# A change to a kernel

A Trainium2 kernel in raw Bass. Each change is traced through the code before it is run; then its result is given, and at the end why.

## The inputs

From the reference program:

~~~python
D_MODEL = 2048
BATCH = 1
SEQ = 256
DEPTH = 1
N_MIXERS = 3
EPS = 1e-6
PLE_DIM = 256
D_FF = -(-8 * D_MODEL // (3 * 256)) * 256
SB_HEAD_DIM = 128
SB_HEADS = D_MODEL // SB_HEAD_DIM
Q_BLOCK = 128
S5_GROUP = 16
S5_GROUPS = D_MODEL // S5_GROUP
S5_STATE = 64
S5_CHUNK = 128
ML_HEADS = 8
ML_QK_DIM = D_MODEL // ML_HEADS // 2
ML_V_DIM = D_MODEL // ML_HEADS
ML_NQK = ML_HEADS * ML_QK_DIM
ML_IN = 2 * ML_NQK + 2 * D_MODEL + 2 * ML_HEADS
ML_CHUNK = 128
N_SB = (DEPTH + 2) // N_MIXERS
N_S5 = (DEPTH + 1) // N_MIXERS
N_ML = DEPTH // N_MIXERS
kernel_name = "hybrid_sb_s5_mlstm_trunk"
_drawn_inputs = setup_inputs
def setup_inputs(seed: int = 0) -> dict:
    key = jax.random.key(seed)
    ks = iter(jax.random.split(key, 40))
    def nrm(shape, scale):
        return jax.random.normal(next(ks), shape, jnp.float32) * scale
    D = D_MODEL
    G, P, GS = S5_GROUPS, S5_STATE, S5_GROUP
    n_idx = jnp.arange(P, dtype=jnp.float32)
    f_bias = jnp.linspace(3.0, 6.0, ML_HEADS, dtype=jnp.float32)
    return {
        "x": nrm((BATCH, SEQ, D), 1.0),
        "p": nrm((DEPTH, BATCH, SEQ, PLE_DIM), 1.0),
        "norm_mix": 1.0 + nrm((DEPTH, D), 0.02),
        "norm_ffn": 1.0 + nrm((DEPTH, D), 0.02),
        "sb_w_in": nrm((N_SB, D, 3 * D), D ** -0.5),
        "sb_q_gain": 1.0 + nrm((N_SB, SB_HEAD_DIM), 0.02),
        "sb_k_gain": 1.0 + nrm((N_SB, SB_HEAD_DIM), 0.02),
        "sb_w_out": nrm((N_SB, D, D), D ** -0.5),
        "s5_w_in": nrm((N_S5, D, D), D ** -0.5),
        "s5_lam_re": -0.5 * jnp.exp(nrm((N_S5, G, P), 0.05)),
        "s5_lam_im": math.pi * n_idx + nrm((N_S5, G, P), 0.05),
        "s5_log_dt": jax.random.uniform(next(ks), (N_S5, G), jnp.float32, math.log(1e-3), math.log(1e-1)),
        "s5_b_re": nrm((N_S5, G, P, GS), (2 * GS) ** -0.5),
        "s5_b_im": nrm((N_S5, G, P, GS), (2 * GS) ** -0.5),
        "s5_c_re": nrm((N_S5, G, GS, P), (2 * P) ** -0.5),
        "s5_c_im": nrm((N_S5, G, GS, P), (2 * P) ** -0.5),
        "s5_d": nrm((N_S5, G, GS), 1.0),
        "s5_w_glu": nrm((N_S5, D, D), D ** -0.5),
        "s5_w_out": nrm((N_S5, D, D), D ** -0.5),
        "ml_w_in": nrm((N_ML, D, ML_IN), D ** -0.5),
        "ml_gate_bias": jnp.concatenate([jnp.zeros((ML_HEADS,), jnp.float32), f_bias])[None, :] + nrm((N_ML, 2 * ML_HEADS), 0.1),
        "ml_head_gain": 1.0 + nrm((N_ML, ML_HEADS, ML_V_DIM), 0.02),
        "ml_w_out": nrm((N_ML, D, D), D ** -0.5),
        "ffn_w_gate": nrm((DEPTH, D, D_FF), D ** -0.5),
        "ffn_w_up": nrm((DEPTH, D, D_FF), D ** -0.5),
        "ffn_w_down": nrm((DEPTH, D_FF, D), D_FF ** -0.5),
        "ple_norm": 1.0 + nrm((DEPTH, D), 0.02),
        "ple_w_gate": nrm((DEPTH, D, D), D ** -0.5),
        "ple_w_proj": nrm((DEPTH, PLE_DIM, D), PLE_DIM ** -0.5),
    }
def setup_inputs(seed=0):
    import zlib
    import numpy as np
    out = dict(_drawn_inputs(seed))
    spreads = {}
    factors = {'norm_mix': 4.145, 'norm_ffn': 4.869, 'sb_q_gain': 8.0, 'sb_k_gain': 8.0, 'ple_norm': 8.0}
    for name, (base, spread) in spreads.items():
        noise = np.random.default_rng([zlib.crc32(name.encode()), seed]).standard_normal(out[name].shape)
        drawn = base * np.exp(spread * noise) if base else spread * noise
        out[name] = __import__('jax').numpy.asarray(drawn.astype(out[name].dtype))
    for name, factor in factors.items():
        out[name] = (out[name] * factor).astype(out[name].dtype)
    return out
~~~

## The kernel

This version passes the check below. Parts that the changes do not touch are left out, as marked.

~~~python
import itertools
from contextlib import ExitStack
import numpy as np
import concourse.bass as bass
from concourse import mybir
F32 = mybir.dt.float32
F32R = mybir.dt.float32r
ACT = mybir.ActivationFunctionType
ALU = mybir.AluOpType
AX_X = mybir.AxisListType.X
P = 128
NT = 512
# ... lines 13 to 17 left out
def trunk(nc, x_in, p_in, g_mix, g_ffn, w_in, g_q, g_k, w_o, w_gate, w_up, w_down, g_ple, w_pg, w_pp, out):
    _, SEQ, D = x_in.shape
    TB = SEQ // P
    KD = D // P
    FF = w_gate.shape[1]
# ... lines 23 to 25 left out
    HEADS = D // HD
    HG = NT // HD
    GROUPS = HEADS // HG
    XN = D // NT
    FN = FF // NT
    CB = NT // P
    assert TB == 2 and HD == P and D % NT == 0 and FF % NT == 0 and KP == 2 and KD == 16 and HG == 4
    D_UNITS = [[2 * i, 2 * i + 1] for i in range(KD // 2)]
    F_UNITS = ([[2 * i, 2 * i + 1] for i in range(6)] + [[c] for c in range(12, 16)]
               + [[2 * i, 2 * i + 1] for i in range(8, KF // 2)])
    G_UNITS = [[2 * i, 2 * i + 1] for i in range(5)] + [[c] for c in range(10, KD)]
    DU, FU, EU = len(D_UNITS), len(F_UNITS), len(G_UNITS) + 1
    AU = 3 * DU
    CU = 2 * DU
    B_HEAD = [(t, D_UNITS[u]) for t in range(2) for u in range(6)] + [(t, D_UNITS[u]) for t in range(2) for u in (6, 7)]
    BH = len(B_HEAD)
    B_END = [B_HEAD.index((t, D_UNITS[7])) for t in range(2)]
    assert all(n % RING == 0 for n in (AU, CU, FU, EU, BH, DU))
    A0 = 0
    B0 = A0 + GROUPS * AU
    B2 = B0 + BH
    C0 = B2 + (XN - 2) * DU
    D0 = C0 + FN * CU
    E0 = D0 + XN * FU
    TA, TBO = 0, 3 * GROUPS
    TC = TBO + XN
    TD = TC + 2 * FN
# ... lines 53 to 73 stand in the diff
        def row(name, shape, dt=F32, where=ctx):
            return where.enter_context(nc.sbuf_tensor(name, shape, dt, align_bytes=ROW))
        def sem(name):
            return ctx.enter_context(nc.semaphore(name))
        x = row("x", [P, TB, D])
        xT = [row("xT_hi", [P, KD, SEQ], F32R), row("xT_lo", [P, KD, SEQ], F32R)]
        pT = [row("pT_hi", [P, KP, SEQ], F32R), row("pT_lo", [P, KP, SEQ], F32R)]
        raw = row("raw", [P, RING, 2, NT])
        w_parts = [row("w_hi", [P, RING, 2, NT], F32R), row("w_lo", [P, RING, 2, NT], F32R)]
        stage = row("stage", [P, TB, NT])
        ident = row("ident", [P, P])
        junk = sb("junk", [P, NT])
        early = sb("early", [P, 1])
        gains = sb("gains", [P, 3 * KD + 2])
        MIX, FFN, PLE, QG, KG = 0, KD, 2 * KD, 3 * KD, 3 * KD + 1
# ... lines 89 to 99 left out
        with ExitStack() as attention:
            def at(name, shape, dt=F32):
                return sb(name, shape, dt, attention)
            def at_row(name, shape, dt=F32):
                return row(name, shape, dt, attention)
            oT = [at_row("oT_hi", [P, HEADS, SEQ], F32R), at_row("oT_lo", [P, HEADS, SEQ], F32R)]
            normed = at_row("normed", [P, TB, NT])
            qT = [at_row("qT_hi", [P, HG, SEQ], F32R), at_row("qT_lo", [P, HG, SEQ], F32R)]
            kT = [at_row("kT_hi", [P, HG, SEQ], F32R), at_row("kT_lo", [P, HG, SEQ], F32R)]
# ... lines 109 to 116 left out
            mix_rows = at_row("mix_rows", [KD, P])
            gain_rows = at_row("gain_rows", [2 * KD + 2, P])
            squares = at("squares", [P, TB, NT])
            softplus = at("softplus", [P, 3 * P])
            neg_log_1m = at("neg_log_1m", [P, 3 * P])
# ... lines 122 to 128 stand in the diff
        T = [ctx.enter_context(nc.psum_tensor(f"T{i}", [P, 2, SEQ], F32)) for i in range(2)]
        O = T[1]
        landed = [sem(f"landed{s}") for s in range(RING)]
        hi_ready = sem("hi_ready")
        lo_ready = sem("lo_ready")
        unit_used = sem("unit_used")
        half_done = sem("half_done")
        acc_free = [[sem(f"acc_free{i}{tb}") for tb in range(TB)] for i in range(2)]
# ... lines 137 to 140 left out
        zeroed = sem("zeroed")
        consts_ready = sem("consts_ready")
        parts_ready = sem("parts_ready")
        gains_turned = sem("gains_turned")
        gains_ready = sem("gains_ready")
# ... lines 146 to 154 stand in the diff
        squares_ready = sem("squares_ready")
        head_ssq_ready = sem("head_ssq_ready")
        head_scale_ready = sem("head_scale_ready")
        z_ready = sem("z_ready")
        act_step = sem("act_step")
# ... lines 160 to 177 left out
        def left(eng, pair, tiles):
            for tb in range(TB):
                eng.wait_ge(acc_free[pair][tb], tiles)
        def rounds_of_set(k):
            return SETS0_T0 + k + 1, SETS0_T1 + k + 1
# ... lines 183 to 186 left out
        def _(sp):
            def load(U, u, blocks, columns):
                n = len(blocks)
                if not isinstance(U, int) or U >= RING:
                    sp.wait_ge(lo_ready, U - RING + 1)
                src = columns[blocks[0] * P:(blocks[0] + n) * P, :].rearrange("(k p) n -> p k n", p=P)
                sp.dma_start(raw[:, slot(u), 0:n, :], src).then_inc(landed[slot(u)], 16)
            def group(g, skip=0):
                for part in range(skip, 3):
                    columns = w_in[:, part * D:(part + 1) * D][:, bass.ts(g, NT)]
                    for u in range(DU):
                        load(A0 + g * AU + part * DU + u, part * DU + u, D_UNITS[u], columns)
# ... lines 199 to 234 left out
        def _(pool):
# ... lines 236 to 248 left out
            def inverse_root(r, ms, n, step):
                t = newton[:, 0:n]
                pool.wait_ge(pool_step, step)
                pool.tensor_tensor(r, ms, minus_half[:, 0:n], ALU.pow).then_inc(pool_step, 1)
                pool.wait_ge(pool_step, step + 1)
                pool.tensor_tensor(t, r, r, ALU.mult).then_inc(pool_step, 1)
                pool.wait_ge(pool_step, step + 2)
                pool.tensor_tensor(t, t, ms, ALU.mult).then_inc(pool_step, 1)
                pool.wait_ge(pool_step, step + 3)
                pool.tensor_scalar(t, t, -0.5, 1.5, ALU.mult, ALU.add).then_inc(pool_step, 1)
                pool.wait_ge(pool_step, step + 4)
                pool.tensor_tensor(r, r, t, ALU.mult).then_inc(pool_step, 1)
            NORM_STEPS = 8
            HEAD_STEPS = 9
            def norm(which, step):
                pool.wait_ge(x_ssq_ready, XN * TB * (which + 1))
                pool.tensor_tensor(pair_sum[:, :, :], x_ssq[:, 0:2, :], x_ssq[:, 2:4, :], ALU.add).then_inc(pool_step, 1)
                pool.wait_ge(pool_step, step + 1)
                pool.tensor_tensor(mean_sq[:, :], pair_sum[:, 0, :], pair_sum[:, 1, :], ALU.add).then_inc(pool_step, 1)
                pool.wait_ge(pool_step, step + 2)
                pool.tensor_scalar(mean_sq[:, :], mean_sq[:, :], 1.0 / D, EPS, ALU.mult, ALU.add).then_inc(pool_step, 1)
                inverse_root(rstd[:, :], mean_sq[:, :], TB, step + 3)
                pool.wait_ge(pool_step, step + 8)
                pool.tensor_tensor(rstd2[:, :], rstd[:, :], rstd[:, :], ALU.mult).then_inc(rstd_ready, 1)
            def head_norm(n, scale, step, pair_before, tiles_before):
                pool.wait_ge(head_ssq_ready, n + 1)
                pool.wait_ge(rstd_ready, 1)
                for tb in range(TB):
                    part = slice(tb * HG, (tb + 1) * HG)
                    pool.tensor_scalar(head_ms[:, part], head_ssq[:, part], rstd2[:, tb:tb + 1], 1.0 / HD,
                                       ALU.mult, ALU.mult).then_inc(pool_step, 1)
                pool.wait_ge(pool_step, step + 2)
                pool.tensor_scalar(head_ms[:, :], head_ms[:, :], EPS, 1.0, ALU.add, ALU.mult).then_inc(pool_step, 1)
                inverse_root(head_r[:, :], head_ms[:, :], HALF_MS, step + 3)
                pool.wait_ge(pool_step, step + 8)
                left(pool, pair_before, tiles_before)
                for tb in range(TB):
                    part = slice(tb * HG, (tb + 1) * HG)
                    last = pool.tensor_scalar(head_scale[:, part], head_r[:, part], rstd[:, tb:tb + 1], scale,
                                              ALU.mult, ALU.mult)
                    last.then_inc(pool_step if tb == 0 else head_scale_ready, 1)
            def store_x(t, pair, tiles):
                left(pool, pair, tiles)
                pool.tensor_copy(x[:, :, bass.ts(t, NT)], stage[:, :, :]).then_inc(x_stored, 1)
# ... lines 293 to 299 left out
            for t in range(XN):
                store_x(t, *B_LEFT[t])
            norm(1, heads_end)
            with nc.Fori(0, XN, engines=[mybir.EngineType.Pool], hint_back_edge=True) as t:
                store_x(t, 0, D_P0 + t + 1)
            norm(2, heads_end + NORM_STEPS)
        @block.scalar
        def _(act):
# ... lines 308 to 310 left out
            def hi(U, u, n):
                act.wait_ge(landed[slot(u)], 16 * (U // RING + 1) if isinstance(U, int) else U * (16 // RING) + 16 - slot(u) * (16 // RING))
                if not isinstance(U, int) or U >= RING:
                    act.wait_ge(unit_used, U - RING + 1)
                act.activation(w_parts[0][:, slot(u), 0:n, :], raw[:, slot(u), 0:n, :], ACT.Copy).then_inc(hi_ready, 1)
            def turn_x(r):
                act.wait_ge(T_ready, r + 1)
                for k in range(2):
                    c = 2 * r + k
                    last = act.activation(xT[0][:, c, :], T[r % 2][:, k, :], ACT.Copy, scale=gains[:, MIX + c:MIX + c + 1])
                last.then_inc(turned_hi, 1)
            def turn_tile(t, gain, k):
                for b in range(2):
                    act.wait_ge(T_ready, SETS0 + 2 * k + b + 1)
                    for i in range(2):
                        c = t * CB + 2 * b + i
# ... lines 327 to 332 stand in the diff
                    act.wait_ge(x_ssq_ready, done * TB + tb)
                    act.activation(junk[:, :], stage[:, tb, :], ACT.Square,
                                   accum_out=x_ssq[:, bass.ds(t, 1), tb:tb + 1].rearrange("p a b -> p (a b)")).then_inc(x_ssq_ready, 1)
            def square_heads(U, tile, n, pair):
                act.wait_ge(head_ssq_ready, n)
                act.wait_ge(half_done, tile + 1)
                act.activation(squares[:, 0, :], acc[pair][0][:, :], ACT.Square)
                act.wait_ge(unit_used, U + 1)
                act.activation(squares[:, 1, :], acc[pair][1][:, :], ACT.Square).then_inc(squares_ready, 1)
            def turn_heads(to, gain, r, pair_of_heads):
                act.wait_ge(T_ready, X_ROUNDS + r + 1)
                act.activation(to[0][:, 2 * pair_of_heads:2 * pair_of_heads + 2, :], T[0][:, :, :], ACT.Copy,
                               scale=gains[:, gain:gain + 1]).then_inc(turned_hi, 1)
            def keep_v(g, U):
                for tb in range(TB):
                    if tb == 0:
                        act.wait_ge(half_done, 3 * g + 3)
                    else:
                        act.wait_ge(unit_used, U + 1)
                    act.activation(v[0][:, tb, :], acc[0][tb][:, :], ACT.Copy, scale=rstd[:, tb:tb + 1]).then_inc(v_hi_ready, 1)
            def softplus_of(h):
# ... lines 354 to 357 left out
                act.activation(softplus[:, :], softplus[:, :], ACT.Exp, scale=-1.0).then_inc(act_step, 1)
                act.wait_ge(act_step, 2 * h + 2)
                act.activation(softplus[:, :], softplus[:, :], ACT.Ln, bias=1.0).then_inc(softplus_ready, 1)
            def weights_of(h, i):
# ... lines 362 to 364 left out
                act.activation(weight_parts[i % 2][0][:, :], weight[i][:, :], ACT.Copy).then_inc(weight_hi_ready, 1)
            def keep_o(h):
                act.wait_ge(o_ready, h + 1)
                act.activation(oT[0][:, bass.ds(h, 1), :].rearrange("p a s -> p (a s)"), O[:, 0, :], ACT.Copy).then_inc(oT_hi_ready, 1)
# ... lines 369 to 376 left out
            def group(g, first=False):
                U0 = A0 + g * AU
                for u in range(AU):
# ... lines 380 to 382 left out
                    hi(U0 + u, u, 2)
                    if first and u == DU:
                        act.wait_ge(T_ready, X_ROUNDS)
                        act.activation(pT[0][:, :, :], T[0][:, :, :], ACT.Copy).then_inc(turned_hi, 1)
# ... lines 387 to 392 left out
                    for part, (to, gain) in enumerate(((qT, QG), (kT, KG))):
                        end = (part + 1) * DU - 1
                        if u == end + 3:
                            square_heads(U0 + end, 3 * g + part, 2 * g + part, part)
                        if u == end + 8:
                            turn_heads(to, gain, 4 * g + 2 * part, 0)
                        if u == min(end + 10, AU - 1):
                            turn_heads(to, gain, 4 * g + 2 * part + 1, 1)
            group(0, first=True)
            with nc.Fori(1, GROUPS, engines=[mybir.EngineType.Activation], hint_back_edge=True) as g:
                group(g)
            for u, (t, blocks) in enumerate(B_HEAD):
                hi(B0 + u, u, len(blocks))
# ... lines 406 to 437 stand in the diff
                        if first:
# ... lines 439 to 445 stand in the diff
                            else:
                                act.wait_ge(unit_used, U0 + DU)
                            act.activation(stage[:, tb, :], acc[0][tb][:, :], ACT.Sigmoid,
                                           scale=rstd[:, tb:tb + 1]).then_inc(sig_ready, 1)
            gate_up(0, first=True)
            with nc.Fori(1, FN, engines=[mybir.EngineType.Activation], hint_back_edge=True) as j:
                gate_up(j)
            def down(n, first=False):
                for u in range(FU):
# ... lines 455 to 464 stand in the diff
            def gate_out(n, U):
                act.wait_ge(rstd_ready, 3)
                act.wait_ge(x_stored, 2 * XN)
                act.wait_ge(T_ready, SETS0 + 2 * E_SET + 2)
                act.wait_ge(x_final, n * TB)
                for tb in range(TB):
                    if tb == 0:
                        act.wait_ge(half_done, TE + 2 * n + 1)
                    else:
                        act.wait_ge(unit_used, U + 1)
                    act.activation(stage[:, tb, :], acc[0][tb][:, :], ACT.Sigmoid,
                                   scale=rstd[:, tb:tb + 1]).then_inc(acc_free[0][tb], 1)
            def store_out(n):
                for tb in range(TB):
                    act.wait_ge(x_final, n * TB + tb + 1)
                    act.dma_start(out[0, tb * P:(tb + 1) * P, :][:, bass.ts(n, NT)],
                                  x[:, tb, bass.ts(n, NT)]).then_inc(out_done, 16)
            def embed(n, first=False):
                U0 = E0 + n * EU
                for u in range(EU):
                    hi(U0 + u, u, len(G_UNITS[u]) if u < EU - 1 else KP)
                    if first and u == 3:
                        square_tile(XN - 1, 0, E_P0, 3 * XN - 1)
                    if first and u == 5:
                        turn_tile(XN - 1, PLE, E_SET)
# ... lines 490 to 496 left out
            gate_out(XN - 1, E0 + XN * EU - 2)
# ... lines 498 to 500 left out
        def _(dve):
            def lo(U, u, n):
                dve.wait_ge(hi_ready, U + 1)
                dve.tensor_tensor(w_parts[1][:, slot(u), 0:n, :], raw[:, slot(u), 0:n, :],
                                  w_parts[0][:, slot(u), 0:n, :].bitcast(F32), ALU.subtract).then_inc(lo_ready, 1)
            def turn_block(c, gain, b, k):
# ... lines 507 to 511 left out
            def turn_tile(t, gain, k):
                for b in range(2):
                    dve.wait_ge(turned_hi, SETS0 + 2 * k + b + 1)
                    turn_block(t * CB + 2 * b, gain, b, 0)
                    turn_block(t * CB + 2 * b + 1, gain, b, 1).then_inc(T_free[b], 1)
# ... lines 517 to 521 left out
            def norm_heads(n, pair, rounds):
                dve.wait_ge(head_scale_ready, n + 1)
                dve.wait_ge(T_ready, X_ROUNDS + rounds)
                for tb in range(TB):
                    factor = head_scale[:, tb * HG:(tb + 1) * HG].unsqueeze(2).broadcast_to([P, HG, HD])
                    dve.tensor_tensor(normed[:, tb, :].rearrange("p (h d) -> p h d", d=HD),
                                      acc[pair][tb][:, :].rearrange("p (h d) -> p h d", d=HD),
                                      factor, ALU.mult).then_inc(acc_free[pair][tb], 1)
            def turn_heads(to, gain, r, pair_of_heads):
                part = slice(2 * pair_of_heads, 2 * pair_of_heads + 2)
                dve.wait_ge(turned_hi, X_ROUNDS + r + 1)
                dve.scalar_tensor_tensor(out=to[1][:, part, :], in0=T[0][:, :, :], scalar=gains[:, gain:gain + 1],
                                         in1=to[0][:, part, :].bitcast(F32), op0=ALU.mult,
                                         op1=ALU.subtract).then_inc(T_free[0], 1)
            def keep_v(g):
                for tb in range(TB):
                    dve.wait_ge(v_hi_ready, TB * g + tb + 1)
                    dve.scalar_tensor_tensor(out=v[1][:, tb, :], in0=acc[0][tb][:, :], scalar=rstd[:, tb:tb + 1],
                                             in1=v[0][:, tb, :].bitcast(F32), op0=ALU.mult,
                                             op1=ALU.subtract).then_inc(acc_free[0][tb], 1)
            def log_terms(h, i):
# ... lines 543 to 547 left out
                dve.scalar_tensor_tensor(out=weight[i][:, :], in0=Z[:, 0:3 * P], scalar=0.0, in1=softplus[:, :],
                                         op0=ALU.min, op1=ALU.subtract).then_inc(z_free, 1)
# ... lines 550 to 552 left out
                dve.tensor_tensor(neg[1][:, :], neg_log_1m[:, :], neg[0][:, :].bitcast(F32),
                                  ALU.subtract).then_inc(neg_lo_ready, 1)
            def exponent(h, i):
                dve.wait_ge(rest_ready, h + 1)
                dve.wait_ge(z_free, h + 1)
                dve.tensor_tensor(weight[i][:, :], weight[i][:, :], R[:, 0:3 * P], ALU.subtract).then_inc(exponent_ready, 1)
            def weights_lo(h, i):
                dve.wait_ge(weight_hi_ready, h + 1)
                parts = weight_parts[i % 2]
                dve.tensor_tensor(parts[1][:, :], weight[i][:, :], parts[0][:, :].bitcast(F32),
                                  ALU.subtract).then_inc(weight_lo_ready, 1)
            def keep_o(h):
                dve.wait_ge(oT_hi_ready, h + 1)
                dve.tensor_tensor(oT[1][:, bass.ds(h, 1), :].rearrange("p a s -> p (a s)"), O[:, 0, :],
                                  oT[0][:, bass.ds(h, 1), :].rearrange("p a s -> p (a s)").bitcast(F32),
                                  ALU.subtract).then_inc(oT_ready, 1)
# ... lines 569 to 578 left out
            def group(g, first=False):
                U0 = A0 + g * AU
                for u in range(AU):
                    if first and u < DU:
                        dve.wait_ge(turned_hi, u + 1)
                        turn_block(2 * u, MIX, u % 2, 0)
                        turn_block(2 * u + 1, MIX, u % 2, 1).then_inc(T_free[u % 2], 1)
                    lo(U0 + u, u, 2)
                    if first and u == DU + 1:
                        dve.wait_ge(gains_turned, 2)
                        dve.tensor_copy(gains[:, KD:], Z[:, KD:3 * KD + 2]).then_inc(gains_ready, 1)
                        dve.wait_ge(gains_ready, 2)
                    if first and u == DU:
                        dve.wait_ge(turned_hi, X_ROUNDS)
                        dve.tensor_tensor(pT[1][:, :, :], T[0][:, :, :], pT[0][:, :, :].bitcast(F32),
                                          ALU.subtract).then_inc(T_free[0], 1)
# ... lines 595 to 600 left out
                    if first and 1 <= u <= DU:
# ... lines 602 to 606 left out
                        dve.tensor_tensor_reduce(junk[:, :], part, part, 1.0, 0.0, ALU.mult, ALU.add,
# ... lines 608 to 612 left out
                    for part, (to, gain) in enumerate(((qT, QG), (kT, KG))):
                        end = (part + 1) * DU - 1
                        if u == end + 3:
                            sum_heads(2 * g + part)
                        if u == end + 6:
                            norm_heads(2 * g + part, part, 4 * g + 2 * part)
                        if u == end + 8:
                            turn_heads(to, gain, 4 * g + 2 * part, 0)
                        if u == min(end + 10, AU - 1):
                            turn_heads(to, gain, 4 * g + 2 * part + 1, 1)
            dve.wait_ge(gains_turned, 1)
            dve.tensor_copy(gains[:, 0:KD], Z[:, 0:KD]).then_inc(gains_ready, 1)
            dve.wait_ge(gains_ready, 1)
            group(0, first=True)
            with nc.Fori(1, GROUPS, engines=[mybir.EngineType.DVE], hint_back_edge=True) as g:
                group(g)
            def add_residual(t, tile, U, pair, k, stores):
                dve.wait_ge(T_ready, SETS0 + 2 * k)
                dve.wait_ge(x_stored, stores)
                dve.wait_ge(x_ssq_ready, (stores + XN) * TB)
                for tb in range(TB):
                    if tb == 0:
                        dve.wait_ge(half_done, tile + 1)
                    else:
                        dve.wait_ge(unit_used, U + 1)
                    dve.tensor_tensor(stage[:, tb, :], acc[pair][tb][:, :], x[:, tb, bass.ts(t, NT)],
                                      ALU.add).then_inc(acc_free[pair][tb], 1)
            for u, (t, blocks) in enumerate(B_HEAD):
                lo(B0 + u, u, len(blocks))
# ... lines 642 to 679 stand in the diff
                    dve.wait_ge(acc_free[0][tb], C_P0 + j + 1)
                    if tb == 0:
                        dve.wait_ge(half_done, TC + 2 * j + 2)
                    else:
                        dve.wait_ge(unit_used, U + 1)
                    dve.tensor_tensor(stage[:, tb, :], stage[:, tb, :], acc[1][tb][:, :], ALU.mult).then_inc(acc_free[1][tb], 1)
            def gate_up(j, first=False):
                U0 = C0 + j * CU
                for u in range(CU):
# ... lines 689 to 699 stand in the diff
                        for tb in range(TB):
                            dve.wait_ge(sig_ready, TB * j + tb + 1)
                            dve.scalar_tensor_tensor(out=stage[:, tb, :], in0=acc[0][tb][:, :], scalar=rstd2[:, tb:tb + 1],
                                                     in1=stage[:, tb, :], op0=ALU.mult, op1=ALU.mult).then_inc(acc_free[0][tb], 1)
            gate_up(0, first=True)
            with nc.Fori(1, FN, engines=[mybir.EngineType.DVE], hint_back_edge=True) as j:
                gate_up(j)
            def down(n, first=False):
                for u in range(FU):
                    lo(D0 + n * FU + u, u, len(F_UNITS[u]))
                    if u == 1:
# ... lines 711 to 721 stand in the diff
            def add_embedding(n, U):
                for tb in range(TB):
                    dve.wait_ge(acc_free[0][tb], E_P0 + n + 1)
                    if tb == 0:
                        dve.wait_ge(half_done, TE + 2 * n + 2)
                    else:
                        dve.wait_ge(unit_used, U + 1)
                    dve.tensor_tensor(stage[:, tb, :], stage[:, tb, :], acc[1][tb][:, :], ALU.mult).then_inc(acc_free[1][tb], 1)
                    dve.wait_ge(acc_free[1][tb], E_P1 + n + 1)
                    part = x[:, tb, bass.ts(n, NT)]
                    dve.tensor_tensor(part, part, stage[:, tb, :], ALU.add).then_inc(x_final, 1)
            def embed(n, first=False):
                U0 = E0 + n * EU
                for u in range(EU):
                    lo(U0 + u, u, len(G_UNITS[u]) if u < EU - 1 else KP)
                    if u == 1:
                        if first:
                            add_residual(XN - 1, TD + XN - 1, E0 - 1, 0, E_SET, 2 * XN - 1)
                        else:
                            add_embedding(n - 1, U0 - 1)
                    if first and u == 5:
                        turn_tile(XN - 1, PLE, E_SET)
            embed(0, first=True)
            with nc.Fori(1, XN, engines=[mybir.EngineType.DVE], hint_back_edge=True) as n:
                embed(n)
            add_embedding(XN - 1, E0 + XN * EU - 1)
        @block.tensor
        def _(pe):
            TERMS = ((0, 0), (0, 1), (1, 0))
            def products(U, u, parts, blocks, pair, start, stop, before):
                pe.wait_ge(lo_ready, U + 1)
                for tb in range(TB):
                    if start:
                        pe.wait_ge(acc_free[pair][tb], before)
                    for i, c in enumerate(blocks):
                        for n, (a, w) in enumerate(TERMS):
                            last = pe.matmul(acc[pair][tb][:, :], parts[a][:, c, tb * P:(tb + 1) * P],
                                             w_parts[w][:, slot(u), i, :],
                                             start=(start and i == 0 and n == 0),
                                             stop=(stop and i == len(blocks) - 1 and n == 2))
                    if tb == TB - 1:
                        last.then_inc(unit_used, 1)
                    elif stop:
                        last.then_inc(half_done, 1)
            def turn(b, source, pairs, before):
                pe.wait_ge(T_free[b], before)
                for k in range(2):
                    for tb in range(TB):
                        last = pe.transpose(T[b][:, k, tb * P:(tb + 1) * P],
                                            source[:, tb, (pairs + k) * P:(pairs + k + 1) * P], ident[:, :])
                last.then_inc(T_ready, 1)
            def turn_stage(k, *stages):
                for pair, tiles in stages:
                    left(pe, pair, tiles)
                turn(0, stage, 0, SETS0_T0 + k)
                turn(1, stage, 2, SETS0_T1 + k)
            def three(out_ap, stationary, moving, start, stop):
                for n, (a, b) in enumerate(TERMS):
                    last = pe.matmul(out_ap, stationary[a], moving[b], start=(start and n == 0),
                                     stop=(stop and n == 2), skip_group_check=True)
                return last
            def scores(h, i, g):
                left_T0 = (X_ROUNDS + 1) // 2 + 4 * (g + 1)
                pe.wait_ge(T_free[0], left_T0)
# ... lines 786 to 793 left out
            def rest(h, i):
                pe.wait_ge(neg_lo_ready, h + 1)
                pe.wait_ge(exponent_ready, h)
                for n, part in enumerate(neg_parts[i % 2]):
                    pe.matmul(R[:, 0:3 * P], later[:, :], part[:, :], start=(n == 0), stop=False)
                    last = pe.matmul(R[:, P:2 * P], ones[:, :], part[:, 2 * P:3 * P], start=False, stop=(n == 1))
                last.then_inc(rest_ready, 1)
# ... lines 801 to 824 left out
            def group(g, first=False):
                U0 = A0 + g * AU
                for u in range(AU):
                    part, k = divmod(u, DU)
                    if first and u < DU:
# ... lines 830 to 834 left out
                        pe.wait_ge(T_free[u % 2], u // 2 + 1)
# ... lines 836 to 839 left out
                    for i in range(2):
                        for m in range(2):
                            if u == (i + 1) * DU + 4 + 2 * m:
                                left(pe, i, (A_P0 + 2 * g, A_P1 + g)[i] + 1)
                                turn(0, normed, 2 * m, (X_ROUNDS + 1) // 2 + 4 * g + 2 * i + m)
                    before = A_P1 + g if part == 1 else A_P0 + 2 * g + part // 2
                    products(U0 + u, u, xT, D_UNITS[k], part % 2, k == 0, k == DU - 1, before)
# ... lines 847 to 858 left out
            with nc.Fori(1, GROUPS, engines=[mybir.EngineType.PE], hint_back_edge=True) as g:
                group(g)
            for u, (t, blocks) in enumerate(B_HEAD):
                attend(u, GROUPS - 1, B_EVERY)
                if blocks[-1] >= HEADS - HG:
# ... lines 864 to 882 stand in the diff
                gate_up(j)
# ... lines 884 to 894 stand in the diff
                down(n)
            def embed(n, first=False):
                for u in range(EU):
                    U = E0 + n * EU + u
                    if first and u == 2:
                        turn_stage(E_SET, (0, E_P0))
# ... lines 901 to 907 stand in the diff
            embed(0, first=True)
            with nc.Fori(1, XN, engines=[mybir.EngineType.PE], hint_back_edge=True) as n:
                embed(n)
_INS = ["x", "p", "norm_mix", "norm_ffn", "sb_w_in", "sb_q_gain", "sb_k_gain", "sb_w_out",
# ... lines 912 to 928 left out
~~~

## The check

Each version is built for the chip and then run in the instruction-level simulator with its race detector on. The run must end, and the outputs must be finite and agree with the reference within bounds. A version can fail by a data race, a semaphore race, a deadlock, NaN or inf, wrong values, a read of memory that it has not written, or a refusal by the build. The simulator fills memory that was never written with NaN and refuses most reads of bytes that still belong to an earlier tile.

## Change 1, to the kernel above

~~~diff
--- before.py
+++ after.py
@@ -53,21 +53,24 @@
     TE = TD + XN
     A_P0, A_P1 = 0, 0
     B_P0, B_P1 = 2 * GROUPS, GROUPS
-    C_P0, C_P1 = B_P0 + XN - 1, B_P1 + 1
+    C_P0, C_P1 = B_P0 + 2, B_P1 + 2
     D_P0 = C_P0 + FN
     E_P0, E_P1 = D_P0 + XN, C_P1 + FN
     X_ROUNDS = KD // 2 + 1
-    B_LEFT = [(0, B_P0 + 1), (1, B_P1 + 1), (0, B_P0 + 2), (0, B_P0 + 3)]
+    B_LEFT = [(0, B_P0 + 1), (1, B_P1 + 1), (0, B_P0 + 2), (1, B_P1 + 2)]
     SETS0 = X_ROUNDS + 4 * GROUPS
     SETS0_T0, SETS0_T1 = (X_ROUNDS + 1) // 2 + 4 * GROUPS, X_ROUNDS // 2
-    C_SET, D_SET, E_SET = XN - 1, XN, 2 * XN - 1
+    C_SET, E_SET = 0, 1
+    LAST = XN - 1
+    F_TURN, H_TURN, P_TURN = 0, LAST, LAST + FN
     A_EVERY, B_EVERY = 3, 2
     R_AT, W_AT = 3, 6
     Q = 32
     QN = P // Q
-    HID_AT, HID_UNITS = 2, 5
-    quadrants = list(itertools.product(range(QN), range(QN)))
-    HID_TURNS = [quadrants[i * QN * QN // HID_UNITS:(i + 1) * QN * QN // HID_UNITS] for i in range(HID_UNITS)]
+    QUADRANTS = list(itertools.product(range(QN), range(QN)))
+    TURN_AT, TURN_UNITS = 2, 5
+    TURN_HI, TURN_LO = TURN_AT + TURN_UNITS + 1, TURN_AT + TURN_UNITS + 2
+    B_ADD, B_TURN, B_UNITS, B_HI, B_LO = (0, 5, 11), (1, 7, 13), 4, (5, 11, 17), (6, 12, 18)
     with ExitStack() as ctx:
         def sb(name, shape, dt=F32, where=ctx):
             return where.enter_context(nc.sbuf_tensor(name, shape, dt, align_bytes=32))
@@ -122,7 +125,7 @@
             weight = [at(f"weight{i}", [P, 3 * P]) for i in range(HG)]
             masks = at("masks", [P, 3, P])
         hT = [row("hT_hi", [P, KF, SEQ], F32R), row("hT_lo", [P, KF, SEQ], F32R)]
-        hid = row("hid", [P, CB, SEQ])
+        side = row("side", [P, CB, SEQ])
         acc = [[ctx.enter_context(nc.psum_tensor(f"acc{i}{tb}", [P, NT], F32)) for tb in range(TB)] for i in range(2)]
         Z = ctx.enter_context(nc.psum_tensor("Z", [P, NT], F32))
         R = ctx.enter_context(nc.psum_tensor("R", [P, NT], F32))
@@ -146,9 +149,9 @@
         T_ready = sem("T_ready")
         T_free = [sem("T_free0"), sem("T_free1")]
         turned_hi = sem("turned_hi")
-        hid_ready = sem("hid_ready")
-        hid_hi_ready = sem("hid_hi_ready")
-        hT_ready = sem("hT_ready")
+        side_ready = sem("side_ready")
+        side_hi_ready = sem("side_hi_ready")
+        side_lo_ready = sem("side_lo_ready")
         x_ssq_ready = sem("x_ssq_ready")
         rstd_ready = sem("rstd_ready")
         pool_step = sem("pool_step")
@@ -327,6 +330,13 @@
                         last = act.activation(xT[0][:, bass.ds(c, 1), :].rearrange("p a s -> p (a s)"), T[b][:, i, :], ACT.Copy,
                                               scale=gains[:, bass.ds(gain + c, 1)])
                     last.then_inc(turned_hi, 1)
+            def side_hi(k, t, gain):
+                act.wait_ge(side_ready, k + 1)
+                for i in range(CB):
+                    c = t * CB + i
+                    last = act.activation(xT[0][:, bass.ds(c, 1), :].rearrange("p a s -> p (a s)"), side[:, i, :], ACT.Copy,
+                                          scale=gains[:, bass.ds(gain + c, 1)])
+                last.then_inc(side_hi_ready, 1)
             def square_tile(t, pair, tiles, done):
                 left(act, pair, tiles)
                 for tb in range(TB):
@@ -406,32 +416,28 @@
                 if u == 1:
                     keep_v(GROUPS - 1, B0 - 1)
                 attend(u, GROUPS - 1, B_EVERY)
-            for u in range(DU):
+            for u in range(2 * DU):
                 hi(B2 + u, u, 2)
-                for t in range(2):
-                    end = B_END[t] - BH
-                    if u == end + 4:
+                for t in range(LAST):
+                    if u == B_ADD[t] + 1:
                         square_tile(t, *B_LEFT[t], XN + t)
-                    if u == end + 6:
-                        turn_tile(t, FFN, t)
-            for u in range(DU):
-                hi(B2 + DU + u, u, 2)
-                if u == 3:
-                    square_tile(2, *B_LEFT[2], XN + 2)
-                if u == 5:
-                    turn_tile(2, FFN, 2)
+                    if u == B_HI[t]:
+                        side_hi(F_TURN + t, t, FFN)
             def hidden_hi(j):
-                act.wait_ge(hid_ready, j + 1)
-                act.activation(hT[0][:, bass.ds(j * CB, CB), :], hid[:, :, :], ACT.Copy).then_inc(hid_hi_ready, 1)
+                act.wait_ge(side_ready, H_TURN + j + 1)
+                act.activation(hT[0][:, bass.ds(j * CB, CB), :], side[:, :, :], ACT.Copy).then_inc(side_hi_ready, 1)
             def gate_up(j, first=False):
                 U0 = C0 + j * CU
                 for u in range(CU):
                     hi(U0 + u, u, 2)
+                    for t in range(LAST):
+                        if first and u == B_HI[t] - 2 * DU:
+                            side_hi(F_TURN + t, t, FFN)
                     if first and u == 3:
-                        square_tile(XN - 1, *B_LEFT[XN - 1], 2 * XN - 1)
+                        square_tile(LAST, *B_LEFT[LAST], 2 * XN - 1)
                     if first and u == 5:
-                        turn_tile(XN - 1, FFN, XN - 1)
-                    if not first and u == HID_AT + HID_UNITS:
+                        turn_tile(LAST, FFN, C_SET)
+                    if not first and u == TURN_HI:
                         hidden_hi(j - 1)
                     if u == DU + 2:
                         act.wait_ge(rstd_ready, 2)
@@ -439,7 +445,7 @@
                             act.wait_ge(T_ready, SETS0 + 2 * C_SET + 2)
                             act.wait_ge(x_stored, XN)
                         else:
-                            act.wait_ge(hid_ready, j)
+                            act.wait_ge(side_ready, H_TURN + j)
                         for tb in range(TB):
                             if tb == 0:
                                 act.wait_ge(half_done, TC + 2 * j + 1)
@@ -455,10 +461,11 @@
                     hi(D0 + n * FU + u, u, len(F_UNITS[u]))
                     if u == 3 and not first:
                         square_tile(n - 1, 0, D_P0 + n, 2 * XN + n - 1)
-                    if first and u == HID_AT + HID_UNITS:
-                        hidden_hi(FN - 1)
-                    if not first and u == 5:
-                        turn_tile(n - 1, PLE, D_SET + n - 1)
+                    if u == TURN_HI:
+                        if first:
+                            hidden_hi(FN - 1)
+                        else:
+                            side_hi(P_TURN + n - 1, n - 1, PLE)
             down(0, first=True)
             with nc.Fori(1, XN, engines=[mybir.EngineType.Activation], hint_back_edge=True) as n:
                 down(n)
@@ -642,38 +649,44 @@
                 if u == 1:
                     keep_v(GROUPS - 1)
                 attend(u, GROUPS - 1, B_EVERY)
-            for u in range(DU):
+            def turn_side(i, n, pair, tiles):
+                if i == 0:
+                    left(dve, pair, tiles)
+                for a, b in QUADRANTS[i * QN * QN // n:(i + 1) * QN * QN // n]:
+                    last = dve.transpose(
+                        side[b * Q:(b + 1) * Q, :, :].rearrange("p c (t s) -> p t c s", t=TB)[:, :, :, a * Q:(a + 1) * Q],
+                        stage[a * Q:(a + 1) * Q, :, :].rearrange("p t (c s) -> p t c s", s=P)[:, :, :, b * Q:(b + 1) * Q])
+                if i == n - 1:
+                    last.then_inc(side_ready, 1)
+            def side_lo(k, t, gain):
+                dve.wait_ge(side_hi_ready, k + 1)
+                for i in range(CB):
+                    c = t * CB + i
+                    last = dve.scalar_tensor_tensor(
+                        out=xT[1][:, bass.ds(c, 1), :].rearrange("p a s -> p (a s)"), in0=side[:, i, :],
+                        scalar=gains[:, bass.ds(gain + c, 1)],
+                        in1=xT[0][:, bass.ds(c, 1), :].rearrange("p a s -> p (a s)").bitcast(F32),
+                        op0=ALU.mult, op1=ALU.subtract)
+                last.then_inc(side_lo_ready, 1)
+            def tiles_of_b(step):
+                for t in range(LAST):
+                    if step == B_LO[t]:
+                        side_lo(F_TURN + t, t, FFN)
+                    if step == B_ADD[t]:
+                        add_residual(t, TBO + t, (B0 + B_END[0], B0 + B_END[1], B2 + DU - 1)[t], B_LEFT[t][0], 0, t)
+                    if B_TURN[t] <= step < B_TURN[t] + B_UNITS:
+                        turn_side(step - B_TURN[t], B_UNITS, *B_LEFT[t])
+            for u in range(2 * DU):
                 lo(B2 + u, u, 2)
-                for t in range(2):
-                    end = B_END[t] - BH
-                    if u == end + 3:
-                        add_residual(t, TBO + t, B2 + end, t, t, t)
-                    if u == end + 6:
-                        turn_tile(t, FFN, t)
-            for u in range(DU):
-                lo(B2 + DU + u, u, 2)
-                if u == 1:
-                    add_residual(2, TBO + 2, B2 + DU - 1, 0, 2, 2)
-                if u == 5:
-                    turn_tile(2, FFN, 2)
-            def turn_hidden(j, u):
-                for a, b in HID_TURNS[u - HID_AT]:
-                    if (a, b) == (0, 0):
-                        for tb in range(TB):
-                            dve.wait_ge(acc_free[1][tb], C_P1 + j + 1)
-                    last = dve.transpose(
-                        hid[b * Q:(b + 1) * Q, :, :].rearrange("p c (t s) -> p t c s", t=TB)[:, :, :, a * Q:(a + 1) * Q],
-                        stage[a * Q:(a + 1) * Q, :, :].rearrange("p t (c s) -> p t c s", s=P)[:, :, :, b * Q:(b + 1) * Q])
-                    if (a, b) == (QN - 1, QN - 1):
-                        last.then_inc(hid_ready, 1)
+                tiles_of_b(u)
             def hidden_lo(j):
-                dve.wait_ge(hid_hi_ready, j + 1)
-                dve.tensor_tensor(hT[1][:, bass.ds(j * CB, CB), :], hid[:, :, :],
-                                  hT[0][:, bass.ds(j * CB, CB), :].bitcast(F32), ALU.subtract).then_inc(hT_ready, 1)
+                dve.wait_ge(side_hi_ready, H_TURN + j + 1)
+                dve.tensor_tensor(hT[1][:, bass.ds(j * CB, CB), :], side[:, :, :],
+                                  hT[0][:, bass.ds(j * CB, CB), :].bitcast(F32), ALU.subtract).then_inc(side_lo_ready, 1)
             def hidden(j, u):
-                if HID_AT <= u < HID_AT + HID_UNITS:
-                    turn_hidden(j, u)
-                if u == HID_AT + HID_UNITS + 1:
+                if TURN_AT <= u < TURN_AT + TURN_UNITS:
+                    turn_side(u - TURN_AT, TURN_UNITS, 1, C_P1 + j + 1)
+                if u == TURN_LO:
                     hidden_lo(j)
             def times_up(j, U):
                 for tb in range(TB):
@@ -689,11 +702,13 @@
                     lo(U0 + u, u, 2)
                     if u == 1:
                         if first:
-                            add_residual(XN - 1, TBO + XN - 1, C0 - 1, 0, XN - 1, XN - 1)
+                            add_residual(LAST, TBO + LAST, C0 - 1, B_LEFT[LAST][0], C_SET, LAST)
                         else:
                             times_up(j - 1, U0 - 1)
+                    if first:
+                        tiles_of_b(2 * DU + u)
                     if first and u == 5:
-                        turn_tile(XN - 1, FFN, XN - 1)
+                        turn_tile(LAST, FFN, C_SET)
                     if not first:
                         hidden(j - 1, u)
                     if u == DU + 2:
@@ -711,11 +726,14 @@
                         if first:
                             times_up(FN - 1, D0 - 1)
                         else:
-                            add_residual(n - 1, TD + n - 1, D0 + n * FU - 1, 0, D_SET + n - 1, XN + n - 1)
+                            add_residual(n - 1, TD + n - 1, D0 + n * FU - 1, 0, C_SET + 1, XN + n - 1)
                     if first:
                         hidden(FN - 1, u)
-                    elif u == 5:
-                        turn_tile(n - 1, PLE, D_SET + n - 1)
+                    else:
+                        if TURN_AT <= u < TURN_AT + TURN_UNITS:
+                            turn_side(u - TURN_AT, TURN_UNITS, 0, D_P0 + n)
+                        if u == TURN_LO:
+                            side_lo(P_TURN + n - 1, n - 1, PLE)
             down(0, first=True)
             with nc.Fori(1, XN, engines=[mybir.EngineType.DVE], hint_back_edge=True) as n:
                 down(n)
@@ -864,19 +882,20 @@
                     pe.wait_ge(oT_ready, blocks[-1] + 1)
                 products(B0 + u, u, oT, blocks, t, blocks[0] == 0, blocks[-1] == KD - 1, (B_P0, B_P1)[t])
             for n in range(XN - 2):
+                pair, tiles = B_LEFT[n + 2]
                 for u in range(DU):
-                    if n == 0 and u in (0, 2):
-                        turn_stage(u // 2, B_LEFT[u // 2])
-                    if n == 1 and u == 2:
-                        turn_stage(2, B_LEFT[2])
-                    products(B2 + n * DU + u, u, oT, D_UNITS[u], 0, u == 0, u == DU - 1, B_P0 + 1 + n)
+                    products(B2 + n * DU + u, u, oT, D_UNITS[u], pair, u == 0, u == DU - 1, tiles - 1)
             def gate_up(j, first=False):
                 for u in range(CU):
                     part, k = divmod(u, DU)
                     if first and u == 2:
-                        turn_stage(C_SET, B_LEFT[XN - 1])
+                        turn_stage(C_SET, B_LEFT[LAST])
                     if first and part == 0:
-                        pe.wait_ge(T_free[k % 2], rounds_of_set(k // 2)[k % 2])
+                        t = D_UNITS[k][-1] // CB
+                        if t < LAST:
+                            pe.wait_ge(side_lo_ready, F_TURN + t + 1)
+                        else:
+                            pe.wait_ge(T_free[k % 2], rounds_of_set(C_SET)[k % 2])
                     products(C0 + j * CU + u, u, xT, D_UNITS[k], part, k == 0, k == DU - 1, (C_P0, C_P1)[part] + j)
             gate_up(0, first=True)
             with nc.Fori(1, FN, engines=[mybir.EngineType.PE], hint_back_edge=True) as j:
@@ -884,11 +903,9 @@
             def down(n, first=False):
                 for u in range(FU):
                     if first and u == 0:
-                        pe.wait_ge(hT_ready, FN - 1)
+                        pe.wait_ge(side_lo_ready, H_TURN + FN - 1)
                     if first and F_UNITS[u][0] == KF - CB:
-                        pe.wait_ge(hT_ready, FN)
-                    if not first and u == 2:
-                        turn_stage(D_SET + n - 1, (0, D_P0 + n))
+                        pe.wait_ge(side_lo_ready, H_TURN + FN)
                     products(D0 + n * FU + u, u, hT, F_UNITS[u], 0, u == 0, u == FU - 1, D_P0 + n)
             down(0, first=True)
             with nc.Fori(1, XN, engines=[mybir.EngineType.PE], hint_back_edge=True) as n:
@@ -901,7 +918,10 @@
                     if u < EU - 1:
                         if first:
                             t, b = divmod(G_UNITS[u][-1] // 2, 2)
-                            pe.wait_ge(T_free[b], rounds_of_set(D_SET + t)[b])
+                            if t < LAST:
+                                pe.wait_ge(side_lo_ready, P_TURN + t + 1)
+                            else:
+                                pe.wait_ge(T_free[b], rounds_of_set(E_SET)[b])
                         products(U, u, xT, G_UNITS[u], 0, u == 0, u == EU - 2, E_P0 + n)
                     else:
                         products(U, u, pT, list(range(KP)), 1, True, True, E_P1 + n)
~~~

### Trace

1. The diff, in order.
- Constants: `C_P0, C_P1`, `B_LEFT`, the set numbers, new `F_TURN, H_TURN, P_TURN`, and step tables `B_ADD/B_TURN/B_HI/B_LO`.
- `hid` becomes `side`, same shape. Three `hid/hT` semaphores become `side_ready`, `side_hi_ready`, `side_lo_ready`.
- ACT: new `side_hi` into `xT[0]`; squares in B and turns in B and D rescheduled; `hidden_hi` moves to unit 8.
- DVE: `turn_side`, `side_lo`, `tiles_of_b`; hidden work uses `turn_side`; D tiles turn on DVE.
- PE: the B turns and D turns are removed, output tile 3 uses pair 1, and the waits before gate, down and embed products change.

2. Constants: XN=4, GROUPS=4, FN=11, KF=44, DU=8, BH=16, X_ROUNDS=9. So B_P0=8, B_P1=4, C_P0=10, C_P1=6, D_P0=21, E_P0=25, E_P1=17. `B_LEFT` is (0,9),(1,5),(0,10),(1,6). Tiles 0 and 2 use pair 0, tiles 1 and 3 use pair 1. Each `add_residual` adds one to `acc_free[pair][tb]`: pair 0 goes 8→10, pair 1 goes 4→6. These totals equal C_P0 and C_P1.

3. Does PE overwrite an unread accumulator? The B2 loop takes `tiles - 1`: tile 2 waits for 9 on pair 0, tile 3 for 5 on pair 1. Those are the increments of tiles 0 and 1. Gate 0 waits for 10 (tile 2 read), up 0 for 6 (tile 3 read). All four are covered.

4. Unit numbers in `add_residual`. `B_HEAD` ends tile 0 at index 13 and tile 1 at 15, matching `B0 + B_END[t]`. Tile 2 ends at B2+7, tile 3 at C0-1. `half_done` rises in tile order, so TBO+t+1 names the right tile. The second halves wait on `unit_used`.

5. DVE steps, 0..15 in B2 and 16+u in gate 0. Adds at 0, 5, 11; turns at 1-4, 7-10, 13-16; lo at 6, 12, 18. ACT hi is at 5, 11, and at C unit 1 (17-16). Each of four turn units takes four of 16 quadrants, so all of `side` is written before `side_ready` rises.

6. Does the transpose read `stage` before it lands? `if i == 0: left(dve, pair, tiles)` waits on the increments attached to both `add_residual` writes. For tile 2 that is acc_free[0]≥10. The same-engine read-after-write has its semaphore.

7. Is `stage` overwritten early? Add t waits `x_stored`≥t and x_ssq_ready≥(t+4)*2, so Pool and ACT have finished tile t-1. DVE transposes precede it in its strict FIFO. Tile 3's add at C unit 1 follows tile 2's last transposes at unit 0. ACT's sigmoid at unit 10 waits T_ready≥SETS0+2, x_stored≥4. Later trips wait side_ready≥3+j, which is the completion of hidden turn j-1.

8. Is `side` overwritten early? Tile 1's first write at step 7 follows `side_lo(0)` at step 6, which waited for `side_hi_ready`≥1. Tile 2 starts at 13 after lo at 12. Hidden 0 starts in gate 1, after lo at C unit 2. Both readers are behind the next writer each time.

9. `side` is now first written in B2, not after B2. It follows two `hT` rows of 44*256*4=45056 bytes, allocated after the attention stack closes, so `side` begins 90112 bytes into the reused area. Could it alias live `oT`? The printed first allocations are the two `oT` rows, 32768 bytes, so `oT` ends well below. Attention scratch near the tail might alias it; lines 109 to 116 are omitted. But add 0 waits unit_used≥B0+14, and that PE unit has `pe.wait_ge(oT_ready, blocks[-1] + 1)`=16. All sixteen heads' outputs, hence their weights and masks, have been consumed. A possible alias is therefore dead before the first write. `hT` itself is still first written in gate 1, after all B products.

10. xT reuse. `side_hi(0)` writes chunks 0..3 after `side_ready`, whose chain includes unit_used≥B0+14, beyond every A product on `xT`. In D, the chunks rewritten are behind D units already retired, beyond all gate products. PE waits `side_lo_ready`; DVE incremented it after waiting for ACT's hi, so both parts are ordered.

11. Gate 0 consumers: k=0,1 wait for lo count 1; 2,3 for 2; 4,5 for 3; 6,7 use T_free≥22 and ≥5. `turn_stage(0,(1,6))` waits T_free[0]≥21, T_free[1]≥4. DVE's `turn_tile` at unit 5 makes these 22 and 5. C_SET=0 gives ACT T_ready≥SETS0+1,+2, the first turns after attention. The removed B turns carried no count still expected.

12. Could this deadlock? With the ring of four that `EU`, `DU` and the slot arithmetic allow (the line with RING is not shown), ACT hi for C0+5 needs unit C0+1 used, which needs only lo count 1. DVE C unit 2 produces count 3 after ACT unit 1's hi; PE needs it only at unit 4. PE units 6 and 7 need DVE unit 5, whose conversion needs at most C0+1. In B2, ACT unit 11 needs B2+7 used; tile 3 starts at B2+8 and needs acc_free[1]≥5 from DVE step 5. ACT square 1 at step 6 follows DVE add 1, which needed only square 0 from step 1. No cycle forms.

13. Hidden counts. F contributes 3. Hidden j makes every side count 4+j: j=0→4, j=5→9, j=10→14. ACT waits H_TURN+j+1 = 4+j. Turns 2..6, hi 8, lo 9, before the next stage users at 10. PE in down 0 waits for 13 (hidden 0..9), then 14 at the unit starting with block 40. Both match.

14. D tiles. n=1: add makes acc_free[0] 22, turn waits D_P0+1=22, side count becomes 15, `side_hi` waits 14+1. n=2 gives 16; n=3 gives 17. Add n-1 waits T_ready≥SETS0+2, already reached. `side` was released by `hidden_lo(10)` for n=1 and by `side_lo` afterwards. Stage reuse waits on x_stored 4,5,6 and squares 16,18,20.

15. Embed: PE waits 15,16,17 for tiles 0..2. Tile 3: set 1 waits acc_free[0]≥25, T_free≥22 and ≥5, then the products wait 23 and 6. T_ready reaches SETS0+4, which `gate_out` expects. Counts agree.

16. Operand legality: `side_lo` reads `side` and `xT[0]`, both starting at partition 0, so the different-quadrant hang of the Trainium skill's VectorE page does not arise. The transposes are single-input 32×32 blocks, the kind that page allows. The value stays gain*x split into hi and lo; DVE transposition only moves it. Space does not grow.

17. Forecast: no fault follows from the printed lines. The riskiest new access is the early `side` write over freed attention memory; the `unit_used` wait in tile 0's `add_residual`, behind oT_ready≥16, closes it. Residual doubt lies in omitted attention lines. The version is expected to pass.

Verdict before the run: it passes the check (chance of passing: 87 in 100).

### Result

The version failed with a data race.

~~~text
RaceCondition: Single-core race (core 0)
WRITE(stage) without proper synchronization with prior op READ(stage) which is DVE instruction #317, but this WRITE is only synchronized with DVE instructions through #316.
Prior Instruction I-3176 : DVE StreamTranspose wait:S[acc_free01]>=9 out=[dt.float32@side_set:[[1024, 32], [128, 2], [256, 4], [1, 32]]] in=[dt.float32@stage_set:[[1024, 32], [128, 8], [1, 32]]] 
Current Instruction I-3204 : DVE TensorTensor wait:S[half_done]>=14 out=[dt.float32@stage_set:[[1024, 128], [1, 512]]] in=[dt.float32@acc10_set:[[512, 128], [1, 512]], dt.float32@x_set+512:[[4096, 128], [1, 512]]] op=AluOpType.add  update:S[acc_free10]++1
~~~

## Why change 1 failed

Another version passed the same check. Against the failing version (the hunks that bear on the fault; 3 others are left out):

~~~diff
--- before.py
+++ after.py
@@ -633,8 +633,9 @@
             group(0, first=True)
             with nc.Fori(1, GROUPS, engines=[mybir.EngineType.DVE], hint_back_edge=True) as g:
                 group(g)
-            def add_residual(t, tile, U, pair, k, stores):
+            def add_residual(t, tile, U, pair, k, sides, stores):
                 dve.wait_ge(T_ready, SETS0 + 2 * k)
+                dve.wait_ge(side_ready, sides)
                 dve.wait_ge(x_stored, stores)
                 dve.wait_ge(x_ssq_ready, (stores + XN) * TB)
                 for tb in range(TB):
@@ -649,9 +650,10 @@
                 if u == 1:
                     keep_v(GROUPS - 1)
                 attend(u, GROUPS - 1, B_EVERY)
-            def turn_side(i, n, pair, tiles):
+            def turn_side(k, i, n, pair, tiles):
                 if i == 0:
                     left(dve, pair, tiles)
+                    dve.wait_ge(side_lo_ready, k)
                 for a, b in QUADRANTS[i * QN * QN // n:(i + 1) * QN * QN // n]:
                     last = dve.transpose(
                         side[b * Q:(b + 1) * Q, :, :].rearrange("p c (t s) -> p t c s", t=TB)[:, :, :, a * Q:(a + 1) * Q],
@@ -673,9 +675,9 @@
                     if step == B_LO[t]:
                         side_lo(F_TURN + t, t, FFN)
                     if step == B_ADD[t]:
-                        add_residual(t, TBO + t, (B0 + B_END[0], B0 + B_END[1], B2 + DU - 1)[t], B_LEFT[t][0], 0, t)
+                        add_residual(t, TBO + t, (B0 + B_END[0], B0 + B_END[1], B2 + DU - 1)[t], B_LEFT[t][0], 0, F_TURN + t, t)
                     if B_TURN[t] <= step < B_TURN[t] + B_UNITS:
-                        turn_side(step - B_TURN[t], B_UNITS, *B_LEFT[t])
+                        turn_side(F_TURN + t, step - B_TURN[t], B_UNITS, *B_LEFT[t])
             for u in range(2 * DU):
                 lo(B2 + u, u, 2)
                 tiles_of_b(u)
@@ -702,7 +704,7 @@
                     lo(U0 + u, u, 2)
                     if u == 1:
                         if first:
-                            add_residual(LAST, TBO + LAST, C0 - 1, B_LEFT[LAST][0], C_SET, LAST)
+                            add_residual(LAST, TBO + LAST, C0 - 1, B_LEFT[LAST][0], C_SET, F_TURN + LAST, LAST)
                         else:
                             times_up(j - 1, U0 - 1)
                     if first:
~~~

The prior access is tile 0's first `dve.transpose` in `turn_side` (waits `acc_free01` at 9), reading `stage`. The current one is `add_residual(1, ...)` at step 5: `half_done`>=14 is TBO+1+1, and x is offset by 512. The message shows that program order on DVE does not count; what counts is a wait or an explicit drain that covers the earlier instruction.

The waits of add 1 miss it. `T_ready` has k=0, so the PE turn that once consumed `stage` no longer guards it. `x_stored`>=1 and `x_ssq_ready`>=10 reach only tile 0's adds. `lo(B2+5)` reaches back through the ring (`unit_used`, `lo_ready`), likely to `lo(B2+1)`, #316 just before #317. `side_ready` reaches DVE only through ACT, whose `side_hi` waits on it at step 5 after `hi(B2+5)`, so no DVE wait carries it before step 6.

`dve.wait_ge(side_ready, sides)` with `sides` = 1, 2, 3 for tiles 1 to 3 really orders the pair. `side` has the mirror gap, not run: `side_lo(0)` reads it at step 6 and tile 1 overwrites it at step 7. `dve.wait_ge(side_lo_ready, k)` closes that.

A chip is likely unharmed. The skill's TensorE page gives VectorE a strict FIFO queue, and its VectorE page describes a drain after each op; the hazard measured there is read-after-write, removed by one intervening op, and `lo` stands between here. It does not state the write-after-read case.

On a chip. Only the checker objects to this; by the code and the pages no harm to the result on a chip follows (not run).

The trace in hindsight. Step 7 went wrong: "DVE transposes precede it in its strict FIFO". It closed a write after a read on queue order, after step 6 had demanded a semaphore for the same engine's read-after-write. Following `side_ready` would have shown its only waiters on ACT, with DVE getting it back through `side_lo` at 6, 12 and 18, one step after each add at 5, 11 and 17. That step even placed tile 3's add right behind tile 2's last transposes.

Step 8 repeats it for `side`: "Both readers are behind the next writer each time" names order, not a wait. Tile 1's turn follows `side_lo(0)` by one step and tile 2's at 13 follows the one at 12, both too close for the ring's reach. Hidden turns and D tiles are many units apart, so there the ring covers them; in the kernel before the change `hid` was protected that way. The passing version has the wait for the second gap too.

To carry over. When a consumer moves from PE to DVE, the engine that also overwrites the buffer, find for each overwrite a wait that reaches the last read; this checker does not accept DVE queue order, and indirect ring waits only cover instructions several units back.
